# A change to a kernel

A Trainium2 kernel in raw Bass. Each change is traced through the code before it is run; then its result is given, and at the end why.

## The inputs

From the reference program:

~~~python
D_MODEL = 1024
BATCH = 1
SEQ = 256
DEPTH = 2
D_MIX = D_MODEL
HEAD_DIM = 64
A_HEADS = 4
A_WIDTH = A_HEADS * HEAD_DIM
A_CHUNK = 128
B_HEADS = 8
B_DK = 64
B_DV = 64
B_WIDTH = B_HEADS * B_DV
B_CONV = 4
B_CHUNK = 64
C_HEADS = 4
C_DK = 32
C_DV = 64
C_KEY = C_HEADS * C_DK
C_WIDTH = C_HEADS * C_DV
C_RANK = 16
C_TAU = 16.0
C_CHUNK = 64
D_FF = 2816
ALPHA = (2.0 * DEPTH) ** 0.25
BETA_INIT = (8.0 * DEPTH) ** -0.25
EPS = 1e-5
SPLITS = (A_WIDTH, A_WIDTH,
          3 * B_WIDTH, B_WIDTH, B_HEADS, B_HEADS,
          C_KEY, C_KEY, C_WIDTH, C_WIDTH, C_RANK)
D_IN = sum(SPLITS)
DEPTH_2 = 1
MIX_WIDTH = D_MODEL
A_WIDTH_2 = MIX_WIDTH // 2
B_WIDTH_2 = MIX_WIDTH - A_WIDTH_2
A_HEADS_2 = A_WIDTH_2 // HEAD_DIM
B_HEADS_2 = B_WIDTH_2 // (2 * HEAD_DIM)
DIL_PATTERNS = ((128, 1), (512, 4), (2048, 16))
BAND_BLOCK = 128
Q_BLOCK = 128
N_EXPERTS = 32
TOP_K = 4
D_FF_2 = D_MODEL
SWIGLU_LIMIT = 7.0
SWIGLU_ALPHA = 1.702
MOE_BLOCK = 128
RMS_EPS = 1e-6
def setup_inputs(seed=0):
    out = dict(first_inputs(seed))
    for name, value in second_inputs(seed + 1).items():
        if name != "x":
            out[name + "_2"] = value
    return out
def setup_inputs(seed=0):
    import zlib
    import numpy as np
    out = dict(_drawn_inputs(seed))
    spreads = {}
    factors = {'sgu_ln_g': 5.6,
     'sgu_ln_b': 8.0,
     'gla_gate_up': 2.705,
     'gla_gate_b': 5.015,
     'gla_norm_g': 2.787,
     'norm1_g_2': 3.433,
     'a_q_norm_g_2': 8.0,
     'a_k_norm_g_2': 8.0,
     'b_q_norm_g_2': 6.852,
     'b_k_norm_g_2': 6.672,
     'lambda_q1_2': 62.232,
     'lambda_k1_2': 200.0,
     'lambda_q2_2': 3.185,
     'diff_norm_g_2': 4.298,
     'b_router_2': 17.279,
     'b_gate_up_2': 38.856,
     'b_down_2': 48.944,
     'norm2_g_2': 2.814}
    for name, (base, spread) in spreads.items():
        noise = np.random.default_rng([zlib.crc32(name.encode()), seed]).standard_normal(out[name].shape)
        drawn = base * np.exp(spread * noise) if base else spread * noise
        out[name] = jnp.asarray(drawn.astype(out[name].dtype))
    for name, factor in factors.items():
        out[name] = (out[name] * factor).astype(out[name].dtype)
    return out
~~~

## The kernel

This version passes the check below. Parts that the changes do not touch are left out, as marked.

~~~python
import math
from contextlib import ExitStack
import concourse.bass as bass
from concourse import mybir
F32 = mybir.dt.float32
ALU = mybir.AluOpType
ACT = mybir.ActivationFunctionType
AX = mybir.AxisListType.X
P = 128
RING = 6
SLOT = 2048
F32R = mybir.dt.float32r
PASSES = ((0, 0), (0, 1), (1, 0))
NEVER = -1e30
def ds1(i):
    return bass.ds(i, 1)
# ... lines 17 to 19 left out
    def take(self, n):
        a = self.at
        self.at += n
        assert self.at <= self.end, (self.at, self.end)
        return self.memory[:, a:a + n]
# ... lines 25 to 28 left out
        self.engine, self.sem, self.n = engine, sem, 0
# ... lines 30 to 47 left out
class Chip:
    def __init__(self, nc, D, T):
        self.nc, self.D, self.T = nc, D, T
        self.KD, self.NT = D // P, T // P
        self.words = 53120
        words = 1900 + (2 * self.NT + 2) * D + self.KD * T + RING * SLOT
        self.memory = nc.alloc_sbuf_tensor("memory", [P, words], F32)
        self.psum = nc.alloc_psum_tensor("banks", [P, 8, 512], F32)
        w = Words(self.memory, 0, words)
        self.ident = w.take(P)
        self.incl = w.take(P)
        self.chunk = w.take(P)
        self.later = w.take(P)
# ... lines 61 to 65 left out
        self.eps = w.take(4)
# ... lines 67 to 72 left out
        self.norm_gb = w.take(2 * D).rearrange("p (s d) -> p s d", s=2)
        self.tmp = w.take(self.NT * D).rearrange("p (t d) -> p t d", t=self.NT)
# ... lines 75 to 82 left out
    def issue(self, sp, loads, lo, hi):
        for n in range(lo, min(hi, len(loads))):
            if n >= RING:
                sp.wait_ge(self.used, n - RING + 1)
            src = loads[n]
            dst = self.ring[:, self.slot(n), 0:src.shape[1] * src.shape[2]]
            sp.dma_start(dst.rearrange("p (a b) -> p a b", a=src.shape[1]), src)\
              .then_inc(self.full[self.slot(n)], 16)
def rows_of(w, l, r0, nrow, c0, c1):
    return w[ds1(l), r0:r0 + nrow * P, c0:c1].rearrange("a (k p) n -> p (a k) n", p=P)
ADA_BLOCK, ADA_ROWS = 1536, 8
def ffn_order(steps):
    order = [("gu", 0, 0), ("gu", 0, 1), ("gu", 1, 0), ("gu", 1, 1), ("y", 0)]
# ... lines 96 to 103 left out
def ffn_loads(chip, l, w1, w3, w2, w_ada, block, F, FT):
    loads = []
# ... lines 106 to 115 left out
    for tt in range(chip.NT):
# ... lines 117 to 121 left out
def post_norm(chip, s, gamma_beta, y_done, skip, eps, after):
    nc, D = chip.nc, chip.D
    H = D // 2
    x, tmp, st, gb, gbT = chip.x, chip.tmp, chip.stats, chip.norm_gb, chip.gbT
# ... lines 126 to 173 left out
        for tt in range(2):
# ... lines 175 to 183 left out
    def scalar(act):
# ... lines 185 to 189 left out
        def normalize(tt):
            a, n = 32 * tt, D if tt == 0 else H
            act.wait_ge(s["scaling"], tt + 1)
            nc.scalar.activation(x[:, tt, 0:n], tmp[:, tt, 0:n], ACT.Identity, bias=st[:, a + 16:a + 17],
                                 scale=st[:, a + 15:a + 16]).then_inc(s["normal"], 1)
# ... lines 195 to 209 left out
def ffn_phase(chip, s, l, loads, base, F, FT, gamma_beta, skip, room, b_ada, mod_row, unfinished, on_gpsimd=None, columns=()):
    nc, D, KD, NT = chip.nc, chip.D, chip.KD, chip.NT
    STEPS, C = F // FT, FT // P
    gate, hidden = (chip.tmp[:, i, :].rearrange("p (t n) -> p t n", t=NT)[:, :, 0:FT] for i in range(2))
# ... lines 214 to 219 left out
    psum = chip.psum
    order = ffn_order(STEPS)
    N = len(order)
    place = {tile: i for i, tile in enumerate(order)}
# ... lines 224 to 243 left out
    with nc.Block() as block:
# ... lines 245 to 345 left out
        def _(act):
            def lead(i):
# ... lines 348 to 379 left out
        def _(dve):
            chain = Chain(dve, s["chain"])
            tt_op = nc.vector.tensor_tensor
            def low(i):
# ... lines 384 to 430 left out
        chain(keep_where(out=m, in_=m, compare_op=ALU.is_ge, fill=0.0, base=0,
                         pattern=[[-64, 2], [0, cols]], channel_multiplier=1))
        chain(keep_where(out=m, in_=m, compare_op=ALU.is_ge, fill=0.0, base=63,
                         pattern=[[64, 2], [0, cols]], channel_multiplier=-1))
    chain(nc.gpsimd.tensor_copy(chip.chunk_col, chip.chunk[:, 0:P:64]))
    chain(keep_where(out=chip.incl, in_=chip.chunk, compare_op=ALU.is_ge, fill=0.0, base=0,
                     pattern=[[1, P]], channel_multiplier=-1))
    chain(keep_where(out=chip.later, in_=chip.chunk, compare_op=ALU.is_gt, fill=0.0, base=0,
                     pattern=[[-1, P]], channel_multiplier=1))
# ... lines 440 to 454 left out
        chain(keep_where(out=m, in_=m, compare_op=ALU.is_ge, fill=0.0, base=0,
                         pattern=[[-2 * half, P // (2 * half)], [0, half]], channel_multiplier=1))
        chain(keep_where(out=m, in_=m, compare_op=ALU.is_ge, fill=0.0, base=half - 1,
                         pattern=[[2 * half, P // (2 * half)], [0, half]], channel_multiplier=-1))
# ... lines 459 to 461 left out
    chain(keep_where(out=m, in_=m, compare_op=ALU.is_ge, fill=0.0, base=0,
                     pattern=[[-32, 4], [0, 64]], channel_multiplier=1))
    chain(keep_where(out=m, in_=m, compare_op=ALU.is_ge, fill=0.0, base=31,
                     pattern=[[32, 4], [0, 64]], channel_multiplier=-1))
def constants(chip, s, x_in, c_in, loads):
    nc, NT = chip.nc, chip.NT
# ... lines 468 to 511 left out
def each_col(v, n):
    return v.unsqueeze(2).to_broadcast([v.shape[0], v.shape[1], n])
def each_block(v, a):
    return v.unsqueeze(1).to_broadcast([v.shape[0], a, v.shape[1]])
A_W, B_W, C_K, C_V = 256, 512, 128, 256
# ... lines 517 to 535 left out
def mix_loads(chip, l, w_in, w_out):
    loads = []
# ... lines 538 to 542 left out
def mix_phase(chip, s, l, loads, base, par, gamma_beta, skip, room):
    nc, D, KD, NT = chip.nc, chip.D, chip.KD, chip.NT
    psum, ident = chip.psum, chip.ident
    w = Words(room, 0, room.shape[1])
    half_rows = [slice(64 * i, 64 * i + 64) for i in range(2)]
    def take3(a, b):
        return w.take(a * b).rearrange("p (a b) -> p a b", a=a)
# ... lines 550 to 563 left out
    X, XT = (per_head(early[:, 1024 * i:1024 * i + 1024]) for i in range(2))
# ... lines 565 to 581 left out
    S = w.take(512).rearrange("p (b g v) -> p b g v", b=2, g=4)
# ... lines 583 to 591 left out
    sp, spa, lg = take3(NT, 136), take3(NT, 136), take3(NT, 136)
# ... lines 593 to 595 left out
    ss, ssr, rn = w.take(32), w.take(32), w.take(32)
# ... lines 597 to 606 left out
    with nc.Block() as block:
        @block.sync
        def _(sp_):
            conv_w, sgu_b, sgu_w, sgu_g, sgu_bb, dt_bias, a_log, gdn_g, gla_g, gup, gb = par
            row = lambda v: v[ds1(l), :].to_broadcast([P, v.shape[1]])
# ... lines 612 to 649 left out
        def _(pe):
# ... lines 651 to 674 left out
            def back(t, bank):
# ... lines 676 to 943 left out
        def _(act):
            copy, func = nc.scalar.copy, nc.scalar.activation
            def evac(n):
# ... lines 947 to 1070 left out
        def _(dve):
            chain = Chain(dve, s["chain"])
            tt_op, ts, stt, cp = nc.vector.tensor_tensor, nc.vector.tensor_scalar, nc.vector.scalar_tensor_tensor, nc.vector.tensor_copy
# ... lines 1074 to 1130 left out
            def squares(tt):
# ... lines 1132 to 1134 left out
            def gated(tt):
# ... lines 1136 to 1141 left out
            def spatial_norm():
                dve.wait_ge(s["sgu_dev"], 1)
                for tt in range(NT):
                    v, st = h[:, tt, A_W:2 * A_W], sgst[:, tt, :]
# ... lines 1146 to 1206 left out
            nc.vector.tensor_reduce(ss.rearrange("p (t h) -> p t h", t=NT), sq, AX, ALU.add).then_inc(s["ss"], 1)
# ... lines 1208 to 1302 left out
HD = 64
ATT_SCALE = HD ** -0.5
LAMBDA_INIT = 0.8 - 0.6 * math.exp(-0.3 * 0)
# ... lines 1306 to 1318 stand in the diff
        self.counts = w.take(NE)
        self.iota = w.take(P)
        self.gate2 = w.take(chip.D)
        self.acc = w.take(chip.NT * chip.D).rearrange("p (t d) -> p t d", t=chip.NT)
WIDE = 3 * P
N_OUT = 4
UNITS = 24
STEPS = 4
ALL = 2 * STEPS
def attend_loads(chip, w_in, w_out):
    project = [w_in[0:1, half * 4 * P:(half + 1) * 4 * P, t * 512:(t + 1) * 512]
               .rearrange("a (k p) n -> p (a k) n", p=P) for t in range(6) for half in range(2)]
    output = [w_out[0:1, 2 * P * i:2 * P * i + 2 * P, :].rearrange("a (k p) n -> p (a k) n", p=P)
              for i in range(N_OUT)]
# ... lines 1333 to 1345 stand in the diff
        self.gatesT = w.take(chip.T)
        self.away, self.count, self.far = (w.take(WIDE) for _ in range(3))
        self.wT = w.take(4 * WIDE).rearrange("p (b c n) -> p b c n", b=2, c=2)
# ... lines 1349 to 1352 left out
        self.lam4 = take3(4, HD)
        self.dg = w.take(P)
        self.st, self.hst = w.take(32), w.take(192)
        self.wr = take3(8, NE)
# ... lines 1357 to 1363 stand in the diff
        self.t_buf = acc[:, 0:4 * WIDE].rearrange("p (b c n) -> p b c n", b=2, c=2)
# ... lines 1365 to 1379 stand in the diff
    halves = [slice(64 * c, 64 * c + 64) for c in range(2)]
    qT = (chip.xT[:, 0:4, :], room.qT_b)
    kT = (chip.xT[:, 4:8, :], room.kT_b)
    head_ss = lambda n: hst[:, 16 * n:16 * n + 16]
# ... lines 1384 to 1392 left out
    with nc.Block() as block:
        @block.sync
        def _(sp):
            row = lambda v: v[0:1, :].to_broadcast([P, v.shape[1]])
            column = lambda v: v.rearrange("a (k p) -> p (a k)", p=P)
            small = [(room.dg, row(diff_g)), (room.br, row(b_router)),
# ... lines 1399 to 1403 left out
            thin += [(gain2T, column(norm2[0:1, :])), (scale2T, column(mod_row[0:1, 4 * D:5 * D])),
                     (shift2T, column(mod_row[0:1, 3 * D:4 * D]))]
            assert len(small) + len(thin) == SMALL
            for dst, src in small:
# ... lines 1408 to 1423 stand in the diff
            sel = nc.gpsimd.affine_select
            nc.gpsimd.iota(room.distance[:, 0:P], pattern=[[-1, P]], base=0, channel_multiplier=1)
            chain(nc.gpsimd.iota(room.distance[:, P:WIDE], pattern=[[-1, 2 * P]], base=P, channel_multiplier=1))
# ... lines 1427 to 1433 left out
            pool.wait_ge(s["count"], 1)
# ... lines 1435 to 1443 left out
            chain(nc.gpsimd.iota(routed.iota, pattern=[[1, P]], base=0, channel_multiplier=0,
                                 allow_small_or_imprecise_dtypes=True))
        POOL_COUNT, POOL_MASKS, POOL_ALL = 7, 11, 14
        @block.tensor
# ... lines 1448 to 1461 stand in the diff
                if part == 0 and t >= 2:
                    pe.wait_ge(s["evac"], t - 1)
                first = True
                for j in range(2):
                    k = 2 * part + j
                    if t == 0:
                        pe.wait_ge(s["x_low"], k + 1)
# ... lines 1469 to 1476 left out
                m.then_inc(s["split_used"], 1)
# ... lines 1478 to 1610 left out
            for tt in range(NT):
# ... lines 1612 to 1617 left out
                if tt == 0:
                    pe.wait_ge(s["shifted"], 1)
                    mm(psum[:, 1, 0:NE], room.ones, room.cst, start=True, stop=True).then_inc(s["cst_mm"], 1)
# ... lines 1621 to 1626 left out
            m.then_inc(s["r_mm"], 1)
            pe.wait_ge(s["rank"], 1)
            pe.wait_ge(s["pchain"], POOL_ALL)
            mm(psum[:, 1, 0:NE], room.before, routed.chosen[:, 0, 0:NE], start=True, stop=True)
            mm(psum[:, 1, NE:2 * NE], room.before, routed.chosen[:, 1, 0:NE], start=True, stop=False)
            mm(psum[:, 1, NE:2 * NE], room.ones, routed.chosen[:, 0, 0:NE], start=False, stop=True)
# ... lines 1633 to 1638 stand in the diff
            m.then_inc(s["tables_turned"], 1)
        @block.scalar
        def _(act):
            copy, func = nc.scalar.copy, nc.scalar.activation
            def lead(u):
                if u % 2 == 0:
                    chip.arrived(act, base + u // 2)
                if u >= 4:
                    act.wait_ge(s["split_used"], u - 3)
                copy(split[:, u % 4, 0, :], chip.ring[:, chip.slot(base + u // 2), 1024 * (u % 2):1024 * (u % 2) + 1024])\
                    .then_inc(s["lead"], 1)
            def x_lead(k):
                act.wait_ge(s["ht"], k + 1)
                func(x_parts[:, 0, k, :], chip.xT[:, k, :], ACT.Identity, bias=shift1T[:, k:k + 1]).then_inc(s["x_lead"], 1)
            def evac(t):
                act.wait_ge(s["split_used"], 4 * t + 4)
                bank = 2 * (t % 2)
                copy(proj[:, :, 512 * t:512 * t + 512], psum[:, bank:bank + 2, :]).then_inc(s["evac"], 1)
# ... lines 1657 to 1678 left out
            def take_w(n):
# ... lines 1680 to 1683 left out
                copy(wT[:, n % 2, 0:src.shape[1], :], src).then_inc(s["wT"], 1)
# ... lines 1685 to 1688 left out
            def take_b(i):
                act.wait_ge(s["mix_turned"], i + 2)
                copy(chip.xT[:, STEPS + i, :], psum[:, pair(STEPS + i) + 1, 0:chip.T]).then_inc(s["mixT"], 1)
# ... lines 1692 to 1696 left out
            def o_deviation(i):
                act.wait_ge(s["d_ss"], i + 1)
                func(o_rms(i), o_ss(i), ACT.Sqrt, bias=chip.eps[:, 2:3], scale=1 / P).then_inc(s["d_rms"], 1)
            func(squares[:, 0:4, :], chip.xT[:, 0:4, :], ACT.Square).then_inc(s["sq_act"], 1)
# ... lines 1701 to 1707 stand in the diff
            for k in range(4, 8):
                x_lead(k)
# ... lines 1710 to 1723 left out
            act.wait_ge(s["ln_in"], 1)
            func(room.hit, room.hit, ACT.Ln).then_inc(s["ln_out"], 1)
            func(st[:, 20:22], st[:, 22:24], ACT.Exp).then_inc(s["lam_e"], 1)
# ... lines 1727 to 1775 left out
            def first_blocks(tt):
                act.wait_ge(s["x_turned"], 2 * tt + 1)
                for k in range(4):
                    m = func(chip.xT[:, k, tt * P:tt * P + P], psum[:, 4 + 2 * tt, k * P:k * P + P], ACT.Identity,
                             scale=gain2T[:, k:k + 1])
                m.then_inc(s["hT_first"], 1)
            for tt in range(NT):
                act.wait_ge(s["x_new"], tt + 1)
                func(chip.tmp[:, tt, :], chip.x[:, tt, :], ACT.Square, accum_out=st[:, tt:tt + 1]).then_inc(s["n_ss"], 1)
                first_blocks(tt)
            act.wait_ge(s["n_ss"], 2)
            func(st[:, 2:4], st[:, 0:2], ACT.Sqrt, bias=chip.eps[:, 2:3], scale=1 / D).then_inc(s["n_rms"], 1)
            act.wait_ge(s["rank"], 1)
            for tt in range(NT):
                m = func(routed.gates[:, tt, :], room.logit[:, tt, :], ACT.Exp, bias=st[:, 10 + tt:11 + tt])
            m.then_inc(s["r_exp"], 1)
        @block.vector
        def _(dve):
            chain = Chain(dve, s["chain"])
            tt_op, ts, stt, cp = nc.vector.tensor_tensor, nc.vector.tensor_scalar, nc.vector.scalar_tensor_tensor, nc.vector.tensor_copy
            red, recip = nc.vector.tensor_reduce, nc.vector.reciprocal
            def low(u):
                dve.wait_ge(s["lead"], u + 1)
                tt_op(split[:, u % 4, 1, :], chip.ring[:, chip.slot(base + u // 2), 1024 * (u % 2):1024 * (u % 2) + 1024],
# ... lines 1800 to 1806 stand in the diff
                    ALU.add, ALU.subtract).then_inc(s["x_low"], 1)
            def finish_rows(tt):
                x = chip.x[:, tt, :]
                chain(tt_op(x, x, chip.norm_gb[:, 0, :], ALU.mult))
                tt_op(x, x, chip.norm_gb[:, 1, :], ALU.add).then_inc(s["x_final"], 1)
            def count_hits(bits):
# ... lines 1813 to 1817 left out
                else:
                    m.then_inc(s["count"], 1)
            def small_ones():
                dve.wait_ge(s["small"], 16 * SMALL)
                chain(tt_op(lam4[:, 0:4:2, :], lam4[:, 0:4:2, :], lam4[:, 1:4:2, :], ALU.mult))
                red(st[:, 22:24], lam4[:, 0:4:2, :], AX, ALU.add).then_inc(s["lam"], 1)
# ... lines 1824 to 1898 left out
            def norm_o(i):
                dve.wait_ge(s["d_rms"], i + 1)
                chain(recip(o_rms(i), o_rms(i)))
                for tt in range(NT):
# ... lines 1903 to 1915 stand in the diff
            scaled(2)
            x_low(1)
# ... lines 1918 to 1931 left out
            dve.wait_ge(s["pchain"], POOL_COUNT)
# ... lines 1933 to 1989 left out
            weigh(7)
            take_o(6)
# ... lines 1992 to 2000 stand in the diff
                chain(tt_op(chip.tmp[:, tt, :], room.gate1, both, ALU.mult))
                tt_op(chip.x[:, tt, :], chip.x[:, tt, :], chip.tmp[:, tt, :], ALU.add).then_inc(s["x_new"], 1)
# ... lines 2003 to 2009 left out
            dve.wait_ge(s["cst_mm"], 1)
            chain(tt_op(room.cst, psum[:, 1, 0:NE], room.br, ALU.add))
# ... lines 2012 to 2020 stand in the diff
                m = stt(logit[:, tt, :], psum[:, 0, tt * NE:tt * NE + NE], st[:, 4 + tt:5 + tt], room.cst, ALU.mult, ALU.add)
            chain(m)
            for tt in range(NT):
                m = nc.vector.max(out=hst[:, 8 * tt:8 * tt + 8], in_=logit[:, tt, :])
            chain(m)
# ... lines 2026 to 2061 stand in the diff
        eng.wait_ge(sem, value)
def first_experts_loads(w_gate_up):
    return [w_gate_up[0:1, 0, k * P:k * P + P, :].rearrange("a p n -> p a n") for k in range(RING)]
# ... lines 2065 to 2068 left out
class ExpertRoom:
    def __init__(self, chip, words):
        w = Words(words, 0, EXPERT_WORDS)
        take3 = lambda a, b: w.take(a * b).rearrange("p (a b) -> p a b", a=a)
        self.bias_row, self.bias = w.take(2048), chip.norm_gb.rearrange("p s d -> p (s d)")
        self.idle = w.take(1)
        self.sel = take3(chip.NT, CAP)
        self.back = take3(chip.NT, P)
        self.scatterT = take3(chip.NT, P)
        self.gate, self.up, self.sig = (w.take(HALF) for _ in range(3))
        self.xeT, self.actT = take3(8, CAP), take3(8, CAP)
        self.ye = w.take(HALF)
# ... lines 2081 to 2083 left out
        self.bias_row, self.bias = w.take(2048), chip.norm_gb.rearrange("p s d -> p (s d)")
        self.sel = w.take(256).rearrange("p (t n) -> p t n", t=2)
        self.idle = w.take(1)
        self.sig = w.take(1024)
# ... lines 2088 to 2091 left out
        self.xeT, self.actT = chip.xT[:, :, 0:P], chip.xT[:, :, P:2 * P]
        rest = w.take(6 * SLOT).rearrange("p (s n) -> p s n", s=6)
        self.rows = [chip.ring[:, i, :] for i in range(6)] + [rest[:, i, :] for i in range(6)]
def experts_phase(chip, s, base, routed, room, gatesT, b_down, w_gate_up, b_gate_up, w_down):
    nc, D, KD, NT = chip.nc, chip.D, chip.KD, chip.NT
    psum, ident = chip.psum, chip.ident
# ... lines 2098 to 2110 left out
    with nc.Block() as block:
        @block.sync
        def _(sp):
# ... lines 2114 to 2121 left out
            def load(e, j, src):
                sp.wait_ge(chip.used, taken(e, j - RING + 1))
                dst = chip.ring[:, slot(e, j), :]
                if len(src.shape) == 3:
                    dst = dst.rearrange("p (c n) -> p c n", c=2)
# ... lines 2127 to 2142 left out
        def _(pool):
            def spread_bias(e):
                pool.wait_ge(s["e_bias_row"], (e + 1) * 16)
                reach(pool, s["gu_read"], e)
                nc.gpsimd.tensor_tensor(room.idle, chip.eps[:, 0:1], chip.eps[:, 1:2], ALU.add)
                nc.gpsimd.partition_broadcast(room.bias, room.bias_row[0:1, :]).then_inc(s["e_bias"], 1)
            spread_bias(0)
            with pool.Fori(1, NE) as e:
                spread_bias(e)
        @block.tensor
# ... lines 2153 to 2159 stand in the diff
                    rows = chip.ring[:, slot(e, k), :]
                    for bank, c0 in ((GATE_BANK, 0), (UP_BANK, D_EXPERT)):
                        for h in range(2):
# ... lines 2163 to 2180 left out
            def turn_back(e):
                pe.wait_ge(s["back"], e)
                pe.wait_ge(s["act"], e)
                for tt in range(NT):
# ... lines 2185 to 2201 stand in the diff
                m.then_inc(s["turned"], 1)
            def scatter(e):
                pe.wait_ge(s["ye"], e)
                pe.wait_ge(s["back_out"], e)
# ... lines 2206 to 2210 left out
            def turn(e):
                gate_up(e, lambda: turn_back(e))
                gather(e)
# ... lines 2214 to 2220 stand in the diff
                for h in range(2):
                    mm(psum[:, ACC + 2 * tt + h, :], gatesT[0:NE, tt * P:tt * P + P], b_down[0:NE, h * 512:h * 512 + 512],
                       start=True, stop=True)
# ... lines 2224 to 2231 left out
        def _(act):
            copy = nc.scalar.copy
            def take_back(e):
                act.wait_ge(s["back_turned"], e)
# ... lines 2236 to 2244 stand in the diff
            def take_ye(e, done):
                act.wait_ge(chip.used, done)
                reach(act, s["scat"], e - 1)
                copy(room.ye, psum[:, Y_BANK, :]).then_inc(s["ye"], 1)
            def take_hidden(e):
# ... lines 2250 to 2262 stand in the diff
            take_back(NE)
            take_ye(NE, taken(NE, D4))
            act.wait_ge(s["scat"], NE)
            copy(routed.acc[:, 0, :], psum[:, 0:2, :].rearrange("p b n -> p (b n)"))
        @block.vector
# ... lines 2268 to 2278 stand in the diff
                    m = ts(room.back[:, tt, :].rearrange("p (h n) -> p h n", h=2),
                           each_block(routed.iota[:, 0:CAP], 2), routed.place[:, tt, ds1(e - 1)],
                           routed.gates[:, tt, ds1(e - 1)], ALU.is_equal, ALU.mult)
                m.then_inc(s["back"], 1)
            def activate(e):
                dve.wait_ge(chip.used, taken(e, G8))
                dve.wait_ge(s["e_bias"], e + 1)
# ... lines 2286 to 2289 left out
                m.then_inc(s["gated"], 1)
                for h in range(2):
# ... lines 2292 to 2294 left out
                    if h == 0:
                        dve.wait_ge(s["gated"], e * 2 + 1)
                        ts(room.gate, room.gate, 7.0, None, ALU.min).then_inc(s["g_ready"], 1)
                m.then_inc(s["gu_read"], 1)
                dve.wait_ge(s["gu_read"], e + 1)
                ts(room.up, room.up, 7.0, -7.0, ALU.min, ALU.max)
                dve.wait_ge(s["sig"], e + 1)
# ... lines 2302 to 2318 stand in the diff
    psum, ident, rows = chip.psum, chip.ident, room.rows
    flat = lambda b, n: psum[:, b:b + n, :].rearrange("p b n -> p (b n)")
    with nc.Block() as block:
        @block.sync
        def _(sp):
            sp.dma_start(room.bias_row[0:1, :],
                         b_gate_up[0:1, ds1(e), :].rearrange("a e n -> (a e) n")).then_inc(s["l_bias_row"], 16)
            for k in range(KD):
                sp.dma_start(rows[k], w_gate_up[0:1, ds1(e), k * P:k * P + P, :]
                             .rearrange("a e p n -> (a e p) n")).then_inc(s["l_rows"], 16)
            for k in range(KD // 2):
                sp.dma_start(rows[KD + k].rearrange("p (c n) -> p c n", c=2),
                             w_down[0:1, ds1(e), 2 * k * P:2 * k * P + 2 * P, :]
                             .rearrange("a e (c p) n -> p (a e c) n", p=P)).then_inc(s["l_rows"], 16)
        @block.gpsimd
        def _(pool):
            pool.wait_ge(s["l_bias_row"], 16)
            nc.gpsimd.partition_broadcast(room.bias, room.bias_row[0:1, :]).then_inc(s["l_bias"], 1)
        @block.tensor
        def _(pe):
            mm = nc.tensor.matmul
            pe.wait_ge(s["l_sel"], 1)
# ... lines 2341 to 2347 stand in the diff
                m = nc.tensor.transpose(psum[:, 5, tt * P:tt * P + P], room.sel[:, tt, :], ident)
            m.then_inc(s["l_turned"], 1)
            pe.wait_ge(s["l_xeT"], 1)
            pe.wait_ge(s["l_rows"], 16 * (KD + KD // 2))
# ... lines 2352 to 2355 left out
            m.then_inc(s["l_gu"], 1)
            pe.wait_ge(s["l_hidden"], 1)
# ... lines 2358 to 2360 left out
            m.then_inc(s["l_turned"], 1)
# ... lines 2362 to 2372 left out
                    m = mm(psum[:, 2 + 2 * tt + b, :], room.selT[:, tt, :], room.ye[:, b * 512:b * 512 + 512],
                           start=True, stop=True)
            m.then_inc(s["l_scat"], 1)
# ... lines 2376 to 2385 stand in the diff
            nc.scalar.activation(room.sig, room.gate, ACT.Sigmoid, scale=1.702).then_inc(s["l_sig"], 1)
            act.wait_ge(s["l_turned"], 2)
            for b in range(2):
# ... lines 2389 to 2391 left out
            copy(room.ye, flat(0, 2)).then_inc(s["l_ye"], 1)
        @block.vector
        def _(dve):
# ... lines 2395 to 2402 stand in the diff
            tt_op(room.up, flat(2, 2), room.bias[:, 1024:2048], ALU.add).then_inc(s["l_summed"], 1)
            dve.wait_ge(s["l_summed"], 1)
            ts(room.gate, room.gate, 7.0, None, ALU.min).then_inc(s["l_capped"], 1)
            ts(room.up, room.up, 7.0, -7.0, ALU.min, ALU.max)
            dve.wait_ge(s["l_sig"], 1)
            tt_op(room.gate, room.gate, room.sig, ALU.mult).then_inc(s["l_gated"], 1)
            dve.wait_ge(s["l_gated"], 1)
            stt(room.gate, room.up, 1.0, room.gate, ALU.add, ALU.mult).then_inc(s["l_hidden"], 1)
# ... lines 2411 to 2434 left out
def second_half(chip, s_attend, s_first, s_late, routed, par, loads, base, n_project, mod_row, w_gate_up, b_gate_up, w_down, b_down):
    nc = chip.nc
    with nc.sbuf_tensor("attend_words", [P, ATTEND_WORDS], F32) as words:
        with nc.sbuf_tensor("attend_parts", [P, PARTS_WORDS], F32R) as parts:
# ... lines 2439 to 2447 stand in the diff
        late_experts(chip, s_late, routed, LateRoom(chip, words), w_gate_up, b_gate_up, w_down)
def finish_phase(chip, s, routed, out):
# ... lines 2450 to 2473 left out
def build(nc, a, out):
    DEPTH, D, F = a["ffn1_w1"].shape
    T = a["x"].shape[1]
    alpha = (2.0 * DEPTH) ** 0.25
    chip = Chip(nc, D, T)
# ... lines 2479 to 2485 left out
    mod_row = nc.dram_tensor("mod_row", (1, 2 * DEPTH * ADA_BLOCK), F32, kind="Internal").ap()
    loads, base = [], []
# ... lines 2488 to 2498 left out
    for l in range(DEPTH):
        def ffn(i, on_gpsimd=None, columns=()):
            block = slice((2 * l + i) * ADA_BLOCK, (2 * l + i + 1) * ADA_BLOCK)
            norm = ("ln1", "ln3")[i]
            with nc.sbuf_tensor(f"ffn_room_{l}_{i}", [P, chip.words - chip.fixed], F32R) as room:
# ... lines 2504 to 2507 left out
        with nc.sbuf_tensor(f"mix_room_{l}", [P, chip.words - chip.fixed], F32) as room:
# ... lines 2509 to 2512 left out
    kept = nc.alloc_sbuf_tensor("kept", [P, ROUTED_WORDS], F32)
    routed = Routed(chip, Words(kept, 0, ROUTED_WORDS))
    experts = (a["w_gate_up_2"], a["b_gate_up_2"], a["w_down_2"])
# ... lines 2516 to 2536 left out
~~~

## The check

Each version is built for the chip and then run in the instruction-level simulator with its race detector on. The run must end, and the outputs must be finite and agree with the reference within bounds. A version can fail by a data race, a semaphore race, a deadlock, NaN or inf, wrong values, a read of memory that it has not written, or a refusal by the build. The simulator fills memory that was never written with NaN and refuses most reads of bytes that still belong to an earlier tile. The race detector takes semaphore waits and drains, with what follows from them, as order. Queue order serves between TensorE's matmuls and transposes, except in the row-tile case below; on another engine it does not order a compute instruction's write after an earlier compute instruction's read, whatever the distance. It also counts as data races, when nothing orders them, two engines on one PSUM bank and 32-partition quadrant, reads included; two matmuls from different row tiles of one tiling mode into one bank and quadrant; and two Pool instructions in which different Q7 cores both read or both write the same 16 partitions, the cores being counted from each operand's start partition. A wait on an engine's compute instruction covers its earlier compute instructions. Most reads of SBUF or PSUM bytes last written under another tensor's name are refused, padding included.

## Change 1, to the kernel above

~~~diff
--- before.py
+++ after.py
@@ -1306,13 +1306,15 @@
 FAR = -1e30
 NE, TOP = 32, 4
 ADA_RING = 2
-ATTEND = ("chain pchain small norm2 mod ones sq_act sq_dve ss rms_all ht x_lead x_low lead low split_used evac count ln_in ln_out "
+ATTEND = ("chain pchain small mod sq_act sq_dve ss rms_all diagonal spread ht x_lead x_low lead low split_used evac count ln_in ln_out "
           "lam lam_e counted x_final sq_heads h_ss h_rms normed heads_turned q_T k_T score scored t_max exp w w_turned wT pv o "
           "d_ss d_rms d_out mix_turned mixT mixed x_new x_turned n_ss n_rms hT_first hT_last cst_mm shifted "
-          "rank r_mm r_exp gates route_mm tables_turned gatesT")
+          "rank r_mm r_exp gates route_mm tables_turned gatesT sel gathered")
 class Routed:
     def __init__(self, chip, w):
-        self.h2 = chip.tmp
+        self.x = chip.x
+        self.gain2T, self.shift2T = w.take(chip.KD), w.take(chip.KD)
+        self.chosen_scaled = w.take(chip.NT * (NE + 1)).rearrange("p (t e) -> p t e", t=chip.NT)
         self.gates = w.take(chip.NT * NE).rearrange("p (t e) -> p t e", t=chip.NT)
         self.chosen = w.take(chip.NT * (NE + 1)).rearrange("p (t e) -> p t e", t=chip.NT)
         self.place = w.take(chip.NT * (NE + 1)).rearrange("p (t e) -> p t e", t=chip.NT)
@@ -1333,13 +1335,20 @@
     return project, output
 SPLIT_WORDS = 4 * SLOT
 PARTS_WORDS = SPLIT_WORDS + 2 * SLOT
+def scale_gathered(dve, chain, sem, count, gathered, out, routed):
+    v = dve.bass.vector
+    dve.wait_ge(sem, count)
+    gathered = gathered.rearrange("p (k n) -> p k n", k=8)
+    n = gathered.shape[2]
+    chain(v.tensor_tensor(out, gathered, each_col(routed.gain2T, n), ALU.mult))
+    return v.tensor_tensor(out, out, each_col(routed.shift2T, n), ALU.add)
 class AttendRoom:
     def __init__(self, chip, parts, later, words, routed):
         w = Words(parts, 0, PARTS_WORDS)
         self.x_parts = w.take(2 * SLOT).rearrange("p (s k t) -> p s k t", s=2, k=chip.KD)
         self.split = w.take(SPLIT_WORDS).rearrange("p (s q n) -> p s q n", s=4, q=2)
         D = chip.D
-        self.gate1, self.shift2, self.scale2, self.b_down = (later[:, i * D:i * D + D] for i in range(4))
+        self.gate1, self.b_down = (later[:, i * D:i * D + D] for i in range(2))
         w = Words(words, 0, words.shape[1])
         take3 = lambda a, b: w.take(a * b).rearrange("p (a b) -> p a b", a=a)
         self.proj = take3(chip.NT, 3072)
@@ -1357,7 +1366,7 @@
         self.br, self.cst = w.take(NE), w.take(NE)
         self.ones, self.before = w.take(P), w.take(P)
         self.gains = w.take(4)
-        self.mod2T = take3(3, chip.KD)
+        self.scale2T = w.take(chip.KD)
         self.logit = take3(chip.NT, NE)
         self.above, self.equal, *self.upto = (take3(chip.NT, NE) for _ in range(4))
         acc = routed.acc.rearrange("p t d -> p (t d)")
@@ -1365,15 +1374,14 @@
         self.rows_rms = acc[:, 4 * WIDE:4 * WIDE + chip.T]
 ATTEND_WORDS = 6144 + 256 + 3 * WIDE + 4 * WIDE + 2048 + 4 * HD + P + 32 + 192 + 8 * NE + 2 * NE + 2 * P + 4 + 24 + 10 * NE
 PIECES = ((0, P), (P, WIDE))
-def attend_phase(chip, s, routed, room, par, loads, base, n_project, b_down, mod_row):
+def attend_phase(chip, s, routed, room, experts, par, loads, base, n_project, b_down, mod_row):
     nc, D, KD, NT = chip.nc, chip.D, chip.KD, chip.NT
     psum, ident = chip.psum, chip.ident
     (norm1, a_q, a_k, b_q, b_k, lq1, lk1, lq2, lk2, diff_g, norm2, w_router, b_router) = par
     proj, st, hst, lam4 = room.proj, room.st, room.hst, room.lam4
     split, x_parts, t_buf, wT = room.split, room.x_parts, room.t_buf, room.wT
     gain1T, scale1T, shift1T = (chip.modT[:, i, :] for i in range(3))
-    gain2T, scale2T, shift2T = (room.mod2T[:, i, :] for i in range(3))
-    gain2 = chip.norm_gb[:, 0, :]
+    gain2T, scale2T, shift2T = routed.gain2T, room.scale2T, routed.shift2T
     SMALL = 4 + 8 + 4 + 3
     OUT = base + n_project
     squares = chip.tmp.rearrange("p t (k n) -> p (t k) n", k=4)
@@ -1408,16 +1416,12 @@
                 sp.dma_start(dst, src).then_inc(s["small"], 16)
             for dst, src in thin:
                 sp.dma_start(dst, src, allow_slow_non_contiguous=True).then_inc(s["small"], 16)
-            chip.issue(sp, loads, base + RING, base + RING + 4)
-            sp.wait_ge(s["x_final"], NT)
-            sp.dma_start(gain2, row(norm2)).then_inc(s["norm2"], 16)
-            chip.issue(sp, loads, base + RING + 4, OUT + RING)
+            chip.issue(sp, loads, base + RING, OUT + RING)
             sp.wait_ge(s["split_used"], UNITS)
-            for i, dst in ((2, room.gate1), (3, room.shift2), (4, room.scale2)):
-                sp.dma_start(dst, mod_row[0:1, i * D:i * D + D].to_broadcast([P, D])).then_inc(s["mod"], 16)
+            sp.dma_start(room.gate1, mod_row[0:1, 2 * D:3 * D].to_broadcast([P, D])).then_inc(s["mod"], 16)
             sp.dma_start(room.b_down[0:NE, :], b_down[0:1, :, :].rearrange("a e n -> (a e) n")).then_inc(s["mod"], 16)
             chip.issue(sp, loads, OUT + RING, OUT + N_OUT + RING)
-            sp.wait_ge(s["mod"], 64)
+            sp.wait_ge(s["mod"], 32)
         @block.gpsimd
         def _(pool):
             chain = Chain(pool, s["pchain"])
@@ -1448,14 +1452,19 @@
         def _(pe):
             mm = nc.tensor.matmul
             def row_sums():
-                pe.wait_ge(s["ones"], 1)
                 for k in range(KD):
                     if k == 0:
                         pe.wait_ge(s["sq_act"], 1)
                     if k == KD // 2:
                         pe.wait_ge(s["sq_dve"], 1)
-                    m = mm(psum[:, 7, 0:chip.T], room.ones, squares[:, k, :], start=(k == 0), stop=(k == KD - 1))
+                    for tt in range(NT):
+                        m = mm(psum[:, 6 + tt, 0:1], squares[:, k, tt * P:tt * P + P], chip.eps[:, 3:4],
+                               start=(k == 0), stop=(k == KD - 1))
                 m.then_inc(s["ss"], 1)
+                pe.wait_ge(s["diagonal"], 1)
+                for tt in range(NT):
+                    m = mm(psum[:, 5, tt * P:tt * P + P], room.ones, room.rows_rms[:, tt * P:tt * P + P], start=True, stop=True)
+                m.then_inc(s["spread"], 1)
             def unit(u):
                 t, part = divmod(u, 4)
                 pe.wait_ge(s["low"], u + 1)
@@ -1633,6 +1642,12 @@
             mm(psum[:, 1, 2 * NE:3 * NE], room.ones, routed.chosen[:, 0, 0:NE], start=True, stop=False)
             mm(psum[:, 1, 2 * NE:3 * NE], room.ones, routed.chosen[:, 1, 0:NE], start=False, stop=True)\
                 .then_inc(s["route_mm"], 1)
+            pe.wait_ge(s["sel"], 1)
+            for k in range(KD):
+                for tt in range(NT):
+                    m = mm(psum[:, 7, k * CAP:k * CAP + CAP], routed.x[:, tt, k * P:k * P + P], experts.sel[:, tt, :],
+                           start=(tt == 0), stop=(tt == NT - 1))
+            m.then_inc(s["gathered"], 1)
             pe.wait_ge(s["gates"], 1)
             for tt in range(NT):
                 m = nc.tensor.transpose(psum[0:NE, 2, tt * P:tt * P + P], routed.gates[:, tt, :], ident)
@@ -1701,7 +1716,8 @@
             lead(0)
             lead(1)
             act.wait_ge(s["ss"], 1)
-            func(room.rows_rms, psum[:, 7, 0:chip.T], ACT.Sqrt, bias=chip.eps[:, 2:3], scale=1 / D).then_inc(s["rms_all"], 1)
+            func(st[:, 26:28].rearrange("p (t n) -> p t n", t=NT), psum[:, 6:8, 0:1], ACT.Sqrt, bias=chip.eps[:, 2:3], scale=1 / D)\
+                .then_inc(s["rms_all"], 1)
             for k in range(4):
                 x_lead(k)
             lead(2)
@@ -1800,7 +1816,7 @@
                       split[:, u % 4, 0, :].bitcast(F32), ALU.subtract).then_inc(s["low"], 1)
             def scaled(k):
                 x = chip.xT[:, k, :]
-                stt(x, x, gain1T[:, k:k + 1], room.rows_rms, ALU.mult, ALU.mult).then_inc(s["ht"], 1)
+                stt(x, x, gain1T[:, k:k + 1], psum[:, 5, 0:chip.T], ALU.mult, ALU.mult).then_inc(s["ht"], 1)
             def x_low(k):
                 dve.wait_ge(s["x_lead"], k + 1)
                 stt(x_parts[:, 1, k, :], chip.xT[:, k, :], shift1T[:, k:k + 1], x_parts[:, 0, k, :].bitcast(F32),
@@ -1903,13 +1919,17 @@
                     o = o_rows(STEPS + i)[:, tt, :]
                     m = stt(o, o, o_rms(i)[:, tt:tt + 1], room.dg, ALU.mult, ALU.mult)
                 m.then_inc(s["d_out"], 1)
-            nc.vector.memset(room.ones, 1.0).then_inc(s["ones"], 1)
+            nc.vector.memset(room.ones, 1.0)
             tt_op(squares[:, 4:8, :], chip.xT[:, 4:8, :], chip.xT[:, 4:8, :], ALU.mult).then_inc(s["sq_dve"], 1)
             chain(stt(gain1T, scale1T, 1.0, gain1T, ALU.add, ALU.mult))
             low(0)
             low(1)
             dve.wait_ge(s["rms_all"], 1)
-            chain(recip(room.rows_rms, room.rows_rms))
+            chain(recip(st[:, 26:28], st[:, 26:28]))
+            for tt in range(NT):
+                m = ts(room.rows_rms[:, tt * P:tt * P + P], ident, st[:, 26 + tt:27 + tt], None, ALU.mult)
+            m.then_inc(s["diagonal"], 1)
+            dve.wait_ge(s["spread"], 1)
             scaled(0)
             scaled(1)
             x_low(0)
@@ -1992,9 +2012,7 @@
             norm_o(2)
             take_o(7)
             norm_o(3)
-            dve.wait_ge(s["norm2"], 16)
-            dve.wait_ge(s["mod"], 64)
-            chain(stt(gain2, room.scale2, 1.0, gain2, ALU.add, ALU.mult))
+            dve.wait_ge(s["mod"], 32)
             for tt in range(NT):
                 dve.wait_ge(*((s["mixed"], 1) if tt == 0 else (chip.used, OUT + N_OUT)))
                 both = psum[:, 2 * tt:2 * tt + 2, :].rearrange("p b n -> p (b n)")
@@ -2012,9 +2030,6 @@
             last_blocks(1)
             dve.wait_ge(s["n_rms"], 1)
             chain(recip(st[:, 4:6], st[:, 2:4]))
-            for tt in range(NT):
-                m = stt(chip.tmp[:, tt, :], chip.x[:, tt, :], st[:, 4 + tt:5 + tt], gain2, ALU.mult, ALU.mult)
-            chain(m)
             dve.wait_ge(s["r_mm"], 1)
             logit = room.logit
             for tt in range(NT):
@@ -2026,36 +2041,39 @@
             last = each_col(hst[:, TOP - 1:16:8], NE)
             tt_op(room.above, logit, last, ALU.is_gt)
             chain(tt_op(room.equal, logit, last, ALU.is_equal))
-            red(hst[:, 16:16 + NT], room.above, AX, ALU.add)
-            a = room.equal
-            for i in range(5):
-                b, n = room.upto[i % 2], 1 << i
-                cp(b[:, :, 0:n], a[:, :, 0:n])
-                chain(tt_op(b[:, :, n:NE], a[:, :, n:NE], a[:, :, 0:NE - n], ALU.add))
-                a = b
-            chain(tt_op(a, a, each_col(hst[:, 16:16 + NT], NE), ALU.add))
-            chain(ts(a, a, TOP + 0.5, None, ALU.is_lt))
-            chain(tt_op(a, a, room.equal, ALU.mult))
-            chain(tt_op(routed.chosen[:, :, 0:NE], room.above, a, ALU.add))
+            chain(red(hst[:, 16:16 + NT], room.above, AX, ALU.add))
+            order = room.upto[0]
+            for tt in range(NT):
+                m = nc.vector.tensor_tensor_scan(out=order[:, tt, :], data0=room.ones[:, 0:NE], data1=room.equal[:, tt, :],
+                                                 initial=hst[:, 16 + tt:17 + tt], op0=ALU.mult, op1=ALU.add)
+            chain(m)
+            chain(stt(order, order, TOP + 0.5, room.equal, ALU.is_lt, ALU.mult))
+            chain(tt_op(routed.chosen[:, :, 0:NE], room.above, order, ALU.add))
             ts(st[:, 10:10 + NT], hst[:, 0:16:8], -1.0, None, ALU.mult).then_inc(s["rank"], 1)
-            for tt in range(NT):
-                m = tt_op(chip.tmp[:, tt, :], chip.tmp[:, tt, :], room.shift2, ALU.add)
+            dve.wait_ge(s["pchain"], POOL_ALL)
+            for tt in range(NT):
+                m = ts(routed.chosen_scaled[:, tt, :], routed.chosen[:, tt, :], st[:, 4 + tt:5 + tt], None, ALU.mult)
             chain(m)
             dve.wait_ge(s["route_mm"], 1)
-            cp(routed.place[:, :, 0:NE], psum[:, 1, 0:2 * NE].rearrange("p (t e) -> p t e", t=NT))
+            chain(cp(routed.place[:, :, 0:NE], psum[:, 1, 0:2 * NE].rearrange("p (t e) -> p t e", t=NT)))
+            for tt in range(NT):
+                m = ts(experts.sel[:, tt, :], routed.iota[:, 0:CAP], routed.place[:, tt, 0:1],
+                       routed.chosen_scaled[:, tt, 0:1], ALU.is_equal, ALU.mult)
+            m.then_inc(s["sel"], 1)
             cp(routed.counts, psum[:, 1, 2 * NE:3 * NE])
             dve.wait_ge(s["r_exp"], 1)
             chain(tt_op(routed.gates, routed.gates, routed.chosen[:, :, 0:NE], ALU.mult))
             chain(red(st[:, 12:14], routed.gates, AX, ALU.add))
             chain(recip(st[:, 12:14], st[:, 12:14]))
             tt_op(routed.gates, routed.gates, each_col(st[:, 12:14], NE), ALU.mult).then_inc(s["gates"], 1)
+            scale_gathered(dve, chain, s["gathered"], 1, psum[:, 7, :], experts.xeT, routed)
             dve.wait_ge(s["tables_turned"], 1)
             cp(room.gatesT[0:NE, :], psum[0:NE, 2, 0:chip.T]).then_inc(s["gatesT"], 1)
-ROUTED_WORDS = 3450
+ROUTED_WORDS = 3532
 LOADS = 12
 CAP = 64
 ACC, GATE_BANK, UP_BANK, Y_BANK, SHARED_BANK = 0, 4, 5, 6, 7
-EXPERTS = ("e_bias_row e_bias gu_read g_ready sig gated hidden sel back back_turned back_out gathered xe "
+EXPERTS = ("e_bias_row e_bias gu_read g_ready sig gated hidden sel back back_turned back_out gathered xe_scaled xe "
            "turned act ye scat")
 def reach(eng, sem, value):
     if not isinstance(value, int) or value > 0:
@@ -2153,7 +2171,7 @@
         def _(pe):
             mm = nc.tensor.matmul
             def gate_up(e, between=None):
-                pe.wait_ge(s["xe"], e + 1)
+                reach(pe, s["xe"], e)
                 reach(pe, s["gu_read"], e)
                 for k in range(G8):
                     pe.wait_ge(chip.full[slot(e, k)], full(e, k))
@@ -2185,17 +2203,17 @@
                     m = nc.tensor.transpose(psum[:, SHARED_BANK, tt * P:tt * P + P], room.back[:, tt, :], ident)
                 m.then_inc(s["back_turned"], 1)
             def gather(e):
-                pe.wait_ge(s["sel"], e + 2)
+                pe.wait_ge(s["sel"], e + 1)
                 reach(pe, s["back_out"], e)
                 for k in range(KD):
                     for tt in range(NT):
                         m = mm(psum[:, SHARED_BANK, k * CAP:k * CAP + CAP],
-                               routed.h2[:, tt, k * P:k * P + P], room.sel[:, tt, :],
+                               routed.x[:, tt, k * P:k * P + P], room.sel[:, tt, :],
                                start=(tt == 0), stop=(tt == NT - 1))
                 m.then_inc(s["gathered"], 1)
             def turn_hidden(e):
                 pe.wait_ge(s["hidden"], e + 1)
-                pe.wait_ge(s["xe"], e + 2)
+                pe.wait_ge(s["xe"], e + 1)
                 for c in range(4):
                     m = nc.tensor.transpose(psum[:, SHARED_BANK, c * P:c * P + P],
                                             room.gate[:, c * P:c * P + P], ident)
@@ -2214,7 +2232,6 @@
                 down(e, G8)
                 turn_hidden(e)
                 scatter(e)
-            gather(-1)
             gate_up(0)
             gather(0)
             for tt in range(NT):
@@ -2236,9 +2253,6 @@
                 reach(act, s["scat"], e - 1)
                 copy(room.scatterT.rearrange("p t n -> p (t n)"), psum[:, SHARED_BANK, 0:NT * P])\
                     .then_inc(s["back_out"], 1)
-            def take_gathered(e):
-                act.wait_ge(s["gathered"], e + 2)
-                copy(room.xeT.rearrange("p k n -> p (k n)"), psum[:, SHARED_BANK, :]).then_inc(s["xe"], 1)
             def sigmoid(e):
                 act.wait_ge(s["g_ready"], e + 1)
                 nc.scalar.activation(room.sig, room.gate, ACT.Sigmoid, scale=1.702).then_inc(s["sig"], 1)
@@ -2250,13 +2264,10 @@
                 act.wait_ge(s["turned"], e + 1)
                 copy(room.actT.rearrange("p (h c) n -> p c h n", h=2),
                      psum[:, SHARED_BANK, :].rearrange("p (c h n) -> p c h n", c=4, h=2)).then_inc(s["act"], 1)
-            take_gathered(-1)
-            take_gathered(0)
             sigmoid(0)
             take_hidden(0)
             with act.Fori(1, NE) as e:
                 take_back(e)
-                take_gathered(e)
                 sigmoid(e)
                 take_ye(e, taken(e, LOADS))
                 take_hidden(e)
@@ -2268,11 +2279,17 @@
         def _(dve):
             tt_op, ts, stt = nc.vector.tensor_tensor, nc.vector.tensor_scalar, nc.vector.scalar_tensor_tensor
             def select(e):
-                reach(dve, s["gathered"], e + 1)
+                reach(dve, s["gathered"], e)
                 for tt in range(NT):
                     m = ts(room.sel[:, tt, :], routed.iota[:, 0:CAP], routed.place[:, tt, ds1(e + 1)],
-                           routed.chosen[:, tt, ds1(e + 1)], ALU.is_equal, ALU.mult)
+                           routed.chosen_scaled[:, tt, ds1(e + 1)], ALU.is_equal, ALU.mult)
                 m.then_inc(s["sel"], 1)
+            def take_gathered(e):
+                dve.wait_ge(s["gathered"], e + 1)
+                gathered = psum[:, SHARED_BANK, :].rearrange("p (k n) -> p k n", k=KD)
+                tt_op(room.xeT, gathered, each_col(routed.gain2T, CAP), ALU.mult).then_inc(s["xe_scaled"], 1)
+                dve.wait_ge(s["xe_scaled"], e + 1)
+                tt_op(room.xeT, room.xeT, each_col(routed.shift2T, CAP), ALU.add).then_inc(s["xe"], 1)
             def select_back(e):
                 reach(dve, s["back_turned"], e - 1)
                 for tt in range(NT):
@@ -2302,17 +2319,18 @@
                 tt_op(room.gate, room.gate, room.sig, ALU.mult).then_inc(s["gated"], 1)
                 dve.wait_ge(s["gated"], e * 2 + 2)
                 stt(room.gate, room.up, 1.0, room.gate, ALU.add, ALU.mult).then_inc(s["hidden"], 1)
-            select(-1)
             select(0)
+            take_gathered(0)
             activate(0)
             with dve.Fori(1, NE) as e:
                 select_back(e)
                 select(e)
+                take_gathered(e)
                 activate(e)
             select_back(NE)
             dve.wait_ge(s["scat"], NE)
             nc.vector.tensor_copy(routed.acc[:, 1, :], psum[:, 2:4, :].rearrange("p b n -> p (b n)"))
-LATE = ("chain l_sel l_gathered l_xeT l_bias_row l_bias l_rows l_gu l_summed l_capped l_sig l_gated l_hidden l_turned "
+LATE = ("chain l_sel l_gathered l_scaled l_xeT l_bias_row l_bias l_rows l_gu l_summed l_capped l_sig l_gated l_hidden l_turned "
         "l_actT l_down l_ye l_selT l_scat")
 def late_round(chip, s, routed, room, w_gate_up, b_gate_up, w_down, e, places):
     nc, D, KD, NT = chip.nc, chip.D, chip.KD, chip.NT
@@ -2341,7 +2359,7 @@
             for k in range(KD):
                 for tt in range(NT):
                     m = mm(psum[:, 6 + k // 4, (k % 4) * P:(k % 4) * P + P],
-                           routed.h2[:, tt, k * P:k * P + P], room.sel[:, tt, :],
+                           routed.x[:, tt, k * P:k * P + P], room.sel[:, tt, :],
                            start=(tt == 0), stop=(tt == NT - 1))
             m.then_inc(s["l_gathered"], 1)
             for tt in range(NT):
@@ -2376,10 +2394,6 @@
         @block.scalar
         def _(act):
             copy = nc.scalar.copy
-            act.wait_ge(s["l_gathered"], 1)
-            for b in range(2):
-                m = copy(room.xeT[:, 4 * b:4 * b + 4, :], psum[:, 6 + b, :].rearrange("p (k n) -> p k n", k=4))
-            m.then_inc(s["l_xeT"], 1)
             act.wait_ge(s["l_turned"], 1)
             copy(room.selT, psum[:, 5, 0:2 * P].rearrange("p (t n) -> p t n", t=2)).then_inc(s["l_selT"], 1)
             act.wait_ge(s["l_capped"], 1)
@@ -2395,8 +2409,14 @@
             tt_op, ts, stt = nc.vector.tensor_tensor, nc.vector.tensor_scalar, nc.vector.scalar_tensor_tensor
             for tt in range(NT):
                 m = ts(room.sel[:, tt, :], places, routed.place[:, tt, ds1(e)],
-                       routed.chosen[:, tt, ds1(e)], ALU.is_equal, ALU.mult)
+                       routed.chosen_scaled[:, tt, ds1(e)], ALU.is_equal, ALU.mult)
             m.then_inc(s["l_sel"], 1)
+            dve.wait_ge(s["l_gathered"], 1)
+            xeT = room.xeT
+            tt_op(xeT, psum[:, 6:8, :].rearrange("p b (k n) -> p (b k) n", k=4), each_col(routed.gain2T, P), ALU.mult)\
+                .then_inc(s["l_scaled"], 1)
+            dve.wait_ge(s["l_scaled"], 1)
+            tt_op(xeT, xeT, each_col(routed.shift2T, P), ALU.add).then_inc(s["l_xeT"], 1)
             dve.wait_ge(s["l_gu"], 1)
             dve.wait_ge(s["l_bias"], 1)
             tt_op(room.gate, flat(0, 2), room.bias[:, 0:1024], ALU.add)
@@ -2439,9 +2459,10 @@
             pass
         with nc.sbuf_tensor("attend_later", [P, PARTS_WORDS], F32) as later:
             room = AttendRoom(chip, parts, later, words, routed)
-            attend_phase(chip, s_attend, routed, room, par, loads, base, n_project, b_down, mod_row)
+            experts = ExpertRoom(chip, words)
+            attend_phase(chip, s_attend, routed, room, experts, par, loads, base, n_project, b_down, mod_row)
             nc.all_engine_barrier(sems_to_clear=s_attend.span())
-            experts_phase(chip, s_first, base + n_project + N_OUT, routed, ExpertRoom(chip, words), room.gatesT, room.b_down,
+            experts_phase(chip, s_first, base + n_project + N_OUT, routed, experts, room.gatesT, room.b_down,
                           w_gate_up, b_gate_up, w_down)
     nc.all_engine_barrier(sems_to_clear=s_first.span())
     with nc.sbuf_tensor("late_room", [P, LATE_WORDS], F32) as words:
~~~

### Trace

1. The hunks, in the diff's order.
   - Semaphores: `norm2` and `ones` go; `diagonal spread sel gathered` come. `Routed` drops `h2` (chip.tmp) for `x`, and takes gain2T, shift2T and chosen_scaled.
   - `scale_gathered` is new. `AttendRoom` keeps only gate1 and b_down in `later`, and scale2T alone.
   - sync: the `gain2`, `shift2` and `scale2` row loads go; `mod` is 32.
   - PE: row sums go to banks 6 and 7, a spread matmul to bank 5, an early gather to bank 7.
   - ACT/DVE: rms goes to st 26:28, a diagonal to rows_rms, and `scaled` reads bank 5.
   - DVE routing: a scan, chosen_scaled, early sel, early xeT.
   - Experts: the gather index shifts by one and `take_gathered` moves from ACT to DVE.
   - Late: sel uses chosen_scaled and xeT is made on DVE.
   - `second_half`: ExpertRoom is built before attend.

2. Space. Routed grows by 8+8+2*33 = 82 words, and 3450+82 = 3532. AttendRoom shrinks by 16. The main memory is 1900+6144+2048+12288 = 22380 words; with kept 3532, attend 12668 and parts 12288 the sum is 50868 words, or 203472 bytes, more than 5 KiB under 208 KiB. That closes.

3. Row sums. `squares[:, k, tt*P...]` as stationary operand and a one-column moving operand give [tokens, 1] in banks 6 and 7. Each bank sees one start at k=0, so the interleaved groups do not clear each other; the Trainium skill's PSUM page makes the clear per bank and quadrant. The result needs `chip.eps[:, 3:4]` to be 1.0. `eps` has four words, but the lines that fill column 3 are left out, so nothing is charged there.

4. Diagonal and spread. Does removing `ones` expose the memset? It precedes `sq_dve` on DVE and PE waits for that at k=4, before using room.ones. `ident * r` summed by ones gives r[n] on every partition, and `scaled` multiplies by it. Order: ss, rms_all, recip, diagonal, spread, ht. low(0) and low(1) need only lead, which ACT issues before its ss wait, so no cycle forms. Units use banks 0 to 3, clear of bank 5.

5. Sync. Two DMAs give 32, DVE waits 32 before gate1, and sync waits 32 before the end, covering b_down. The merged issue range base+RING to OUT+RING is the same total.

6. Ranking. The old doubling prefix sum plus the count above is now state = 1*state + equal, from initial hst[:,16+tt], each link chained. The cut at 4.5 and the product with equal are the same arithmetic. chosen_scaled reads column 32 of chosen, which DVE does not write; `pchain` POOL_ALL precedes it, and also covers iota, Pool's last chained write.

7. Early gather. experts.sel lies at words 2049 to 2177, inside proj's 6144 words of the same tensor. PE's reads of proj end before the `mixed` and `used` waits on DVE, ACT's before n_rms, so the overwrite is ordered by them as far as printed lines go. Bank 7: DVE's last_blocks(1) precedes sel, and PE waits sel 1. For each k, tt=0 starts and tt=1 stops before the next k, so bit clearing harms nothing. Each sum is x times r, then gain2T and shift2T: the old h2. Empty slots get shift2T instead of 0, but `back` holds zero for them, so nothing of theirs is scattered.

8. Expert loop counts. select(0) makes sel 1; gather(0) waits 1 and makes gathered 1; take_gathered(0) waits 1 and makes xe 1; gate_up(1) waits xe 1. At e=16: sel 17, gathered 17, xe 17, and turn_hidden waits 17. At e=31, index 32 is the sentinel column and xe reaches 32. gate_up(0) does not wait; its xeT comes from attend, before the all-engine barrier.
   Can DVE overwrite xeT while gate_up(e) reads it? gather(e) follows gate_up(e) on PE, and the wait on gathered covers it. Bank 7 passes from ACT by back_out(e), to DVE by gathered, back to PE by xe. The new DVE step precedes activate(e), whose matmuls are already issued ahead of gather(e); no cycle.

9. Back weights in this loop. `room.back` uses place and gates, not sel, so the scaled sel does not reach its scatter. Here the factor r enters once.

10. Late round. sel becomes `is_equal * chosen_scaled`. DVE makes xeT from banks 6 and 7 after l_gathered, with l_scaled between its two writes, and then signals l_xeT. Order closes. But sel has a second reader: `nc.tensor.transpose(psum[:, 5, tt * P:tt * P + P], room.sel[:, tt, :], ident)`, copied to room.selT, then `mm(psum[:, 2 + 2 * tt + b, :], room.selT[:, tt, :], room.ye...)`. Is that scatter matrix still 0/1? It is not: each entry is now r of its token. Before, chosen made it 1. The accumulation after l_scat is left out and not in the diff, so it was right for an unscaled scatter and still weights by the same amount. The late expert output of each token is multiplied by 1/rms(x) once too often.

11. Is this round met? It serves tokens beyond CAP = 64 of an expert. 256 tokens by 4 choices over 32 experts average 32, and `b_router_2` is enlarged 17.279 times, with the shared shift term adding further skew, so an expert above 64 is likely. The counts themselves cannot be formed from the printed lines. How far r lies from 1 is also open: x is the normalized row plus a gated mixer output, so it is not held at 1.

12. Weighing. Orders, banks and counts close in attend and in the expert loop. The one fault found is the scaled selT: finite numbers, wrong by a factor r for overflow tokens. No race or stall precedes it. The forecast is wrong values, with doubt about whether overflow occurs and how far r departs from 1.

Verdict before the run: it gives wrong values (chance of passing: 35 in 100).

### Result

The version passed the check.

## Why change 1 passed

A near version failed with a data race:

~~~text
RaceCondition: Single-core race (core 0)
READ(kept) without proper synchronization with prior op WRITE(kept) which is Pool instruction #125, but this READ is only synchronized with Pool instructions through #124.
Prior Instruction I-9917 :  PL Memset wait:S[phase1]>=11 out=[dt.float32@kept_set+178:[[3532, 128], [33, 2]]] mode=Const constant=0 
[cut]
~~~

From that version to this one:

~~~diff
--- before.py
+++ after.py
@@ -2051,4 +2051,5 @@
             chain(tt_op(routed.chosen[:, :, 0:NE], room.above, order, ALU.add))
             ts(st[:, 10:10 + NT], hst[:, 0:16:8], -1.0, None, ALU.mult).then_inc(s["rank"], 1)
+            dve.wait_ge(s["pchain"], POOL_ALL)
             for tt in range(NT):
                 m = ts(routed.chosen_scaled[:, tt, :], routed.chosen[:, tt, :], st[:, 4 + tt:5 + tt], None, ALU.mult)
~~~

The riskiest new access is `routed.chosen_scaled[:, tt, :], routed.chosen[:, tt, :]`. It reads all 33 columns of `chosen`, while the Vector engine writes only `routed.chosen[:, :, 0:NE]`. Column 32 comes from Pool.

In `Routed`, 8 + 8 + 66 + 64 = 146 words precede `chosen`, so its column 32 lies at 178 and 211. The message names exactly that write: `Memset ... kept_set+178:[[3532, 128], [33, 2]]`, Pool instruction #125, with the read covered only through #124. The reader's name is cut off; it is likely this `ts`.

The single differing line, `dve.wait_ge(s["pchain"], POOL_ALL)`, puts all chained Pool work before the read. Nothing else did so in time: the tensor engine's own `POOL_ALL` wait reaches the Vector engine only through `route_mm`, which is awaited after this read. That later wait would still have covered `routed.iota`.

Before the change, the printed Vector reads of `chosen` in this phase stopped at column 31. Column 32 was read in `select`, after the all-engine barrier.

The deciding rule, from the check and the message, is that a read needs a wait covering the Pool write. The Trainium skill agrees: engines synchronise only through semaphores.

On a chip. No chip run of this version is shown, and a pass in the simulator leaves that open.

The trace in hindsight. Step 6 closed the deciding access correctly. The forecast went wrong in steps 11 and 12.

Step 10 reads the code rightly: `room.sel` now holds `chosen_scaled`, and the transpose makes `room.selT` from it for the scatter. The passing version still has these lines, so by the printed code the late scatter carries an extra 1/rms. The pass shows only that the check did not expose it. Likely no expert overflows, or the effect stays within bounds; neither was run separately.

Step 11 computed a mean of 256 * 4 / 32 = 32 against `CAP = 64`, then called overflow likely from the enlarged `b_router_2` and the shared shift term. No printed count supports that, and the forecast rested on it.

Step 7 placed `experts.sel` but not `experts.xeT`. With HALF at 512, as the one-bank copy into `ye` implies, `xeT` is words 4225 to 4737, also inside `proj`. The totals of step 2 recount correctly.

To carry over. When a new operation reads a whole row that earlier code read only in part, find who writes the extra column and check that a wait covering that writer precedes the read. A fault on a path taken only for overflow decides a forecast only if the inputs are shown to reach it.
